# A change to a kernel

A Trainium2 kernel in Tile. Each change is traced through the code before it is run; then its result is given, and at the end why.

## The inputs

From the reference program:

~~~python
D_MODEL = 1024
BATCH = 1
SEQ = 1024
DEPTH = 1
PLE_DIM = 256
ATTN_HEADS = 8
ATTN_KV_HEADS = 2
ATTN_HEAD_DIM = 64
ATTN_GROUPS = ATTN_HEADS // ATTN_KV_HEADS
WINDOW = 128
ATTN_BLOCK = 128
ROPE_THETA = 10000.0
DN_HEADS = 4
DN_HEAD_DIM = 128
DN_CONV = 4
DN_CHUNK = 64
D_FF = 4 * D_MODEL
EPS = 1e-6
ATTN_Q = ATTN_HEADS * ATTN_HEAD_DIM
ATTN_KV = ATTN_KV_HEADS * ATTN_HEAD_DIM
DN_W = DN_HEADS * DN_HEAD_DIM
MIX_WIDTH = ATTN_Q + DN_W
SPLIT_SIZES = (ATTN_Q, ATTN_KV, ATTN_KV, DN_W, DN_W, DN_W, DN_W, DN_HEADS, DN_HEADS)
D_IN = sum(SPLIT_SIZES)
CONV_CH = 3 * DN_W
D_MIX = D_MODEL
POOL_WINDOWS = (2, 4, 8, 16)
POOL_GROUPS = len(POOL_WINDOWS)
POOL_CH = 64
POOL_WIDTH = POOL_GROUPS * POOL_CH
MAX_WIN = max(POOL_WINDOWS)
HGRN_WIDTH = D_MIX - POOL_WIDTH
HGRN_HEAD_DIM = 128
HGRN_HEADS = HGRN_WIDTH // HGRN_HEAD_DIM
CHUNK = 64
D_FF_2 = 4 * D_MODEL
RMS_EPS = 1e-5
IN_WIDTH = POOL_WIDTH + 4 * HGRN_WIDTH
_drawn_inputs = setup_inputs
def setup_inputs(seed=0):
    out = dict(first_inputs(seed))
    for name, value in second_inputs(seed + 1).items():
        if name != "x":
            out[name + "_2"] = value
    return out
def setup_inputs(seed=0):
    import zlib
    import numpy as np
    out = dict(_drawn_inputs(seed))
    spreads = {}
    factors = {'norm_mix': 3.431,
     'dn_norm': 5.731,
     'sinks': 64.0,
     'norm_mlp': 8.507,
     'norm_ple': 200.0,
     'p': 6.068,
     'w_ple_gate': 8.0,
     'w_ple_proj': 6.09}
    for name, (base, spread) in spreads.items():
        noise = np.random.default_rng([zlib.crc32(name.encode()), seed]).standard_normal(out[name].shape)
        drawn = base * np.exp(spread * noise) if base else spread * noise
        out[name] = __import__('jax').numpy.asarray(drawn.astype(out[name].dtype))
    for name, factor in factors.items():
        out[name] = (out[name] * factor).astype(out[name].dtype)
    return out
~~~

## The kernel

This version passes the check below. Parts that the changes do not touch are left out, as marked.

~~~python
import numpy as np
from contextlib import ExitStack
import concourse.bass as bass
import concourse.tile as tile
from concourse import mybir
from concourse._compat import with_exitstack
F32 = mybir.dt.float32
F32R = mybir.dt.float32r
I32 = mybir.dt.int32
ACTF = mybir.ActivationFunctionType
ALU = mybir.AluOpType
AX = mybir.AxisListType
S = 1024
D = 1024
KD = D // 128
H = 512
NC = S // 128
COLS = {}
_n = 0
for _name, _w in [
    ("norm_mix", 8), ("norm_mlp", 8), ("norm_ple", 8), ("norm_final", 8), ("norm_mix_2", 8),
    ("norm_mlp_2", 8), ("final_2", 8), ("conv", 48), ("dn_norm", 1), ("hgrn_g", 6), ("lb", 6),
# ... lines 23 to 26 left out
NSMALL = _n
CC = {}
# ... lines 29 to 35 left out
NCONST, NFIRST = _n, 256
TAPS = None
BK = {}
@with_exitstack
def block_kernel(ctx: ExitStack, tc: tile.TileContext, A):
    nc = tc.nc
    V, SC, G, PE = nc.vector, nc.scalar, nc.gpsimd, nc.tensor
    const = ctx.enter_context(tc.tile_pool(name="const", bufs=1))
    pt = ctx.enter_context(tc.tile_pool(name="pt", bufs=2))
    pw = ctx.enter_context(tc.tile_pool(name="pw", bufs=3))
    pu = ctx.enter_context(tc.tile_pool(name="pu", bufs=32))
    ph = ctx.enter_context(tc.tile_pool(name="ph", bufs=1))
    pd = ctx.enter_context(tc.tile_pool(name="pd", bufs=1))
    psm = ctx.enter_context(tc.tile_pool(name="psm", bufs=2, space=bass.MemoryType.PSUM))
    psx = ctx.enter_context(tc.tile_pool(name="psx", bufs=2, space=bass.MemoryType.PSUM))
    dram = ctx.enter_context(tc.tile_pool(name="dram", bufs=1, space=bass.MemoryType.DRAM))
    def tl(pool, tag, bufs, w=H, dt=F32):
        return pool.tile([128, w], dt, tag=tag, name=tag, bufs=bufs)
    def tt(tag):
        return tl(pt, tag, TBUFS[tag])
    def ty(i):
        return tl(ph, f"y{i}", NY[i])
    def tz():
        return tl(ph, "z", NZ)
    def tx():
        return tl(ph, "x", NX, H + 3)
    def td(role, lane, dt=F32):
        return tl(pd, f"{role}{lane}", 2 if role == "tmp" else 1, dt=dt)
    turn = [0, 0, 0]
    def nxt(i, n):
        turn[i] = (turn[i] + 1) % n
        return turn[i]
    def tr(dt=F32):
        i = nxt(0, 24)
        return td(ROLES[i // 3], i % 3, dt)
    def th(h, k):
        i = HTAGS[h][k]
        return tx()[:, 0:H] if i == "x" else tz() if i == "z" else ty(int(i))
    def tu():
        return pu.tile([128, H], F32R, tag="u", name="u")
    def mmps():
        return psm.tile([128, H], F32, tag="m", name="m")
    def axps(lane=None):
        lane = nxt(1, 3) if lane is None else lane
        return psx.tile([128, H], F32, tag=f"x{lane}", name=f"x{lane}")
    def sm(w, tag):
        return tl(pt, tag, 3, w)
    def tap(name, t):
        if TAPS is not None and name in TAPS:
            nc.sync.dma_start(out=TAPS[name], in_=t)
    smalls = const.tile([128, NSMALL], F32, name="smalls")
    nc.scalar.dma_start(out=smalls, in_=A["smalls"])
    consts = [const.tile([128, n], F32, name=f"consts{i}") for i, n in enumerate((NFIRST, NCONST - NFIRST))]
    def small(name, i=0, n=1):
        a = COLS[name][0] + i
        return smalls[:, a:a + n]
    def cst(name):
        a, b = CC[name]
        return consts[0][:, a:b] if b <= NFIRST else consts[1][:, a - NFIRST:b - NFIRST]
    ident, triu, slow = cst("ident"), cst("triu"), cst("slow")
    ones = const.tile([128, 128], F32, name="ones")
    V.memset(ones, 1.0)
    def mask(l):
        a = cst("masks")[:, l * 64:(l + 1) * 64].rearrange("p (n b) -> p n b", b=1 << l)
        return a.unsqueeze(1).to_broadcast([128, 4, 64 >> l, 1 << l])
    def b4(ap, n=4):
        return ap.unsqueeze(1).to_broadcast([128, n, 128])
    def g4(t, n=4):
        return t.rearrange("p (a b) -> p a b", a=n)
    def col4(ap3):
        return ap3.to_broadcast([128, ap3.shape[1], 128])
    def odd(t, l, n=1):
        if n == 1:
            return t.rearrange("p (n x b) -> p n x b", x=2, b=1 << l)[:, :, 1]
        return t.rearrange("p (c n x b) -> p c n x b", c=n, x=2, b=1 << l)[:, :, :, 1]
    def half4(t, l):
        return t[:, 0:256].rearrange("p (c n b) -> p c n b", c=4, b=1 << l)
    def hs(h):
        return slice(h * H, (h + 1) * H)
    def cs(c):
        return slice(c * 128, (c + 1) * 128)
    def split(src, hi, lo, eng=V):
        SC.copy(hi, src)
        eng.tensor_tensor(lo, src, hi.bitcast(F32), ALU.subtract)
    early = []
    def load_w(src, queue=nc.sync):
        if early and queue is nc.sync:
            return early.pop(0)
        raw = tl(pw, "wr", 2, 1024)[:, :src.shape[-1]]
        queue.dma_start(out=raw, in_=src)
        hi, lo = [tl(pw, t, 3, 1024, F32R)[:, :src.shape[-1]] for t in ("wh", "wl")]
        split(raw, hi, lo)
        return hi, lo
    def acc(ps, w, off, x):
        whi, wlo = w
        for k, (xh, xl) in enumerate(x):
            s = slice(off + k * 128, off + (k + 1) * 128)
            PE.matmul(ps, whi[:, s], xh, start=(k == 0), stop=False)
            PE.matmul(ps, whi[:, s], xl, start=False, stop=False)
            PE.matmul(ps, wlo[:, s], xh, start=False, stop=(k == len(x) - 1))
    def rsqrt(v, r, a):
        V.tensor_scalar(r.bitcast(I32), v.bitcast(I32), 1, None, ALU.arith_shift_right)
        V.tensor_scalar(r.bitcast(I32), r.bitcast(I32), -1.0, float(0x5F3759DF), ALU.mult, ALU.add)
        for _ in range(3):
            V.tensor_tensor(a, r, r, ALU.mult)
            V.scalar_tensor_tensor(a, v, -0.5, a, ALU.mult, ALU.mult)
            V.scalar_tensor_tensor(r, a, 1.5, r, ALU.add, ALU.mult)
        return r
    def rms(x, eps, r=None):
        a = tt("ac")
        SC.activation(a, x[0], ACTF.Square)
        for k in range(1, KD):
            sq = tt("sq")
            if r is not None and k % 2:
                G.tensor_tensor(sq, x[k], x[k], ALU.mult)
            else:
                SC.activation(sq, x[k], ACTF.Square)
            V.tensor_tensor(a, a, sq, ALU.add)
        yield
        ps = axps()
        for c in range(4):
            PE.matmul(ps[:, c:c + 1], a[:, cs(c)], ones[:, 0:1], start=True, stop=True)
        v, r, w = sm(4, "v4"), sm(4, "r4") if r is None else r, sm(4, "a4")
        V.tensor_scalar(v, ps[:, 0:4], 1.0 / D, eps, ALU.mult, ALU.add)
        rsqrt(v, r, w)
        return (yield from spread(r))
    def spread(r):
        d = tt("ac")
        V.tensor_tensor(g4(d), b4(ident), col4(r.unsqueeze(2)), ALU.mult)
        yield
        ps = axps()
        PE.matmul(ps, ones, d, start=True, stop=True)
        return ps
    def scaled(x, g, r):
        u = []
        for k in range(KD):
            f = tt("f")
            V.scalar_tensor_tensor(f, x[k], g[:, k:k + 1], r, ALU.mult, ALU.mult)
            hi, lo = tu(), tu()
            split(f, hi, lo, G if k % 2 else V)
            u.append((hi, lo))
        return u
    def normed(x, g, eps):
        return scaled(x, g, (yield from rms(x, eps)))
    def proj(u, srcs, evac, halves=(0, 1), head=0, tail=0, between=None, per=1):
        n = len(srcs)
        two = lambda a, b: [range(i, min(i + 2, b)) for i in range(a, b, 2)]
        steps = [(g, (h,)) for h in halves for g in two(0, head)]
        steps += [(g, halves) for g in two(head, n - tail)]
        steps += [(g, (h,)) for h in halves for g in two(n - tail, n)]
        for g, hv in steps:
            ws = [load_w(srcs[i]) for i in g]
            for h in hv:
                for i, w in zip(g, ws):
                    for m in range(per):
                        ps = mmps()
                        acc(ps, w, m * len(u[h]) * 128, u[h])
                        evac(i * per + m, h, ps)
                        tick()
                        yield
                if between is not None and h == 0 and g[-1] == n - 1:
                    between()
    def run(*tasks):
        for t in tasks:
            for _ in t:
                pass
    def value(task):
        while True:
            try:
                next(task)
            except StopIteration as e:
                return e.value
    beside = []
    def tick():
        for t in beside[:]:
            if next(t, "end") == "end":
                beside.remove(t)
    def aside(task):
        next(task)
        beside.append(task)
    def weave(tasks, fill=None, rate=1.0):
        tasks, live, due = list(tasks), {}, 0.0
        while tasks or live:
            for lane in range(3):
                if lane not in live and tasks:
                    live[lane] = tasks.pop(0)(lane)
                    break
# ... lines 223 to 226 left out
            while due >= 1:
                due -= 1
                if fill is not None:
                    next(fill, None)
        if fill is not None:
            run(fill)
    def mix_new(name):
        return {"d": dram.tile([D, S], F32, name=name), "u": {}, "done": set()}
    def mix_out(mix, i, h, f, direct):
        mix["done"].add((h, i))
        if direct:
            hi, lo = tu(), tu()
            split(f, hi, lo)
            mix["u"][h, i] = (hi, lo)
        else:
            nc.sync.dma_start(out=mix["d"][cs(i), hs(h)], in_=f)
    def mix_in(mix, h, rows):
        x = []
        for i in rows:
            if (h, i) not in mix["u"]:
                f = tt("f")
                nc.sync.dma_start(out=f, in_=mix["d"][cs(i), hs(h)])
                hi, lo = tu(), tu()
                split(f, hi, lo)
                mix["u"][h, i] = (hi, lo)
            x.append(mix["u"][h, i])
        return x
    def mixed(mix, h, rows):
        while not all((h, i) in mix["done"] for i in rows):
            yield
    def out_first(mix, rows, W, per, src, dst, *halves):
        n = [0]
        def ev(i, h, ps):
            n[0] += 1
            f = tt(("sq", "ac")[n[0] % 2])
            nc.sync.dma_start(out=f, in_=src[cs(i), hs(h)])
            V.tensor_tensor(f, ps, f, ALU.add)
            nc.sync.dma_start(out=dst[cs(i), hs(h)], in_=f)
        x = {}
        for h in halves:
            yield from mixed(mix, h, rows)
            x[h] = mix_in(mix, h, rows)
        yield from proj(x, W, ev, halves, per=per)
    def out_last(mix, rows, W, per, src, h):
        def ev(i, h, ps):
            x = th(h, i)
            nc.sync.dma_start(out=x, in_=src[cs(i), hs(h)])
            V.tensor_tensor(x, ps, x, ALU.add)
            hh[h][i] = x
        yield from mixed(mix, h, rows)
        yield from proj({h: mix_in(mix, h, rows)}, W, ev, (h,), per=per)
    def head_out(lane, new, o, eps, gcol, gate, mix, i, h, direct, row=None):
        sq = new()
        SC.activation(sq, o, ACTF.Square)
        v, r, a = sm(4, "hv"), sm(4, "hr"), sm(4, "ha")
        V.tensor_reduce(v, g4(sq), AX.X, ALU.add)
        if row is not None:
            V.tensor_tensor(v, v, row, ALU.mult)
            V.tensor_tensor(v, v, row, ALU.mult)
        V.tensor_scalar(v, v, 1.0 / 128, eps, ALU.mult, ALU.add)
        rsqrt(v, r, a)
        if row is not None:
            V.tensor_tensor(r, r, row, ALU.mult)
        G.tensor_tensor(g4(o), g4(o), col4(r.unsqueeze(2)), ALU.mult)
        yield
        ps = axps(lane)
        for c in range(4):
            PE.transpose(ps[:, cs(c)], o[:, cs(c)], ident)
        f = new()
        V.scalar_tensor_tensor(f, ps, gcol, gate, ALU.mult, ALU.mult)
        mix_out(mix, i, h, f, direct)
    class Parts(list):
        def __init__(self, f):
            self.f, self.task = f, [None, None]
        def __call__(self):
            def go(h):
                self.append((yield from self.f(h)))
            h = self.task.index(None)
            self.task[h] = go(h)
            aside(self.task[h])
        def __getitem__(self, h):
            if len(self) <= h:
                run(*self.task[:h + 1])
            return list.__getitem__(self, h)
    def norm(gname, eps):
        return Parts(lambda h: normed(hh[h], small(gname, 0, KD), eps))
    xs, hm = dram.tile([D, S], F32, name="xs"), dram.tile([D, S], F32, name="hm")
    hh = [[None] * KD, [None] * KD]
    mix = mix_new("mix1")
    xx, xg, u, Rs = [[], []], [[], []], [None, None], [None, None]
    r8 = const.tile([128, NC], F32, name="r8")
    def start(h):
        for k in range(KD):
            t = th(h, k)
            nc.sync.dma_start(out=t, in_=A["xT"][cs(k), hs(h)])
            xx[h].append(t)
        for k in range(KD):
            hi, lo, g = tu(), tu(), small("norm_mix", k)
            SC.activation(hi, xx[h][k], ACTF.Copy, scale=g)
            V.scalar_tensor_tensor(lo, xx[h][k], g, hi.bitcast(F32), ALU.mult, ALU.subtract)
            xg[h].append((hi, lo))
        Rs[h] = td("b", 1 + h)
        SC.copy(Rs[h], value(rms(xx[h], 1e-6, r8[:, 4 * h:4 * h + 4])))
    early += [load_w(A["w_in"][16 + i], nc.scalar) for i in range(2)]
    nc.scalar.dma_start(out=consts[0], in_=A["consts"][:, 0:NFIRST])
    start(0)
    nc.scalar.dma_start(out=consts[1], in_=A["consts"][:, NFIRST:])
    ba = const.tile([128, 64], F32, name="ba")
    ba3 = ba.rearrange("p (c x) -> p c x", c=NC)
    wba = const.tile([128, 128], F32R, name="wba")
    w3 = wba.rearrange("p (k c) -> p k c", k=KD)
    rawba = td("tmp", 2)[:, 0:64]
    nc.scalar.dma_start(out=rawba, in_=A["w_ba"])
    r3 = rawba.rearrange("p (k c) -> p k c", k=KD)
    SC.copy(w3[:, :, 0:8], r3)
    V.tensor_tensor(w3[:, :, 8:16], r3, w3[:, :, 0:8].bitcast(F32), ALU.subtract)
    def gates_in(h):
        ps = mmps()
        for k in range(KD):
            for i in range(2):
                PE.matmul(ps[0:16, :], w3[:, k], xg[h][k][i], start=(k == 0 and i == 0), stop=(k == KD - 1 and i == 1))
        baF = td("tmp", h)
        SC.copy(baF[0:16, :], ps[0:16, :])
        baT = axps()
        for c in range(4):
            PE.matmul(baT[:, c * 8:c * 8 + 8], baF[0:16, cs(c)], cst("sel")[0:16, :], start=True, stop=True)
        V.tensor_tensor(
            ba3[:, 4 * h:4 * h + 4], baT[:, 0:32].rearrange("p (c x) -> p c x", c=4),
            r8[:, 4 * h:4 * h + 4].unsqueeze(2).to_broadcast([128, 4, 8]), ALU.mult,
        )
    def attn_in():
        cosT, sinT = [td("a", 0), td("a", 1)], [td("a", 2), td("b", 0)]
        dst = [td(r, i) for r in "cdeg" for i in range(3)]
        dst = [dst[2 * i:2 * i + 2] for i in range(6)]
        def rope_in(h):
            for t, n in ((cosT, "cos"), (sinT, "sin")):
                nc.scalar.dma_start(out=t[h], in_=A[n][:, hs(h)])
                G.tensor_tensor(t[h], t[h], Rs[h], ALU.mult)
        def ev(i, h, ps):
            x = td("tmp", nxt(2, 3))
            SC.activation(x, ps, ACTF.Copy, scale=0.125 if i < 4 else 1.0)
            pp = axps()
            d = dst[i][h]
            if i < 5:
                PE.matmul(pp, cst("perm"), x, start=True, stop=True)
                t = tt("r")
                V.tensor_tensor(t, pp, sinT[h], ALU.mult)
                G.tensor_tensor(x, x, cosT[h], ALU.mult)
                G.tensor_tensor(d, x, t, ALU.add)
            else:
                for c in range(4):
                    PE.transpose(pp[:, cs(c)], x[:, cs(c)], ident)
                V.tensor_tensor(g4(d), g4(pp), col4(r8[:, 4 * h:4 * h + 4].unsqueeze(2)), ALU.mult)
        rope_in(0)
        t = proj(xg, [A["w_in"][16 + i] for i in range(6)], ev, head=6)
        for i in range(XB):
            next(t)
# ... lines 384 to 387 left out
        gates_in(0)
        u[0] = scaled(xx[0], small("norm_mix", 0, KD), Rs[0])
        run(t)
        gates_in(1)
        u[1] = scaled(xx[1], small("norm_mix", 0, KD), Rs[1])
        return dst[:4], dst[4], dst[5]
    qkv = attn_in()
    def c3(name, w=32):
        t = const.tile([128, w], F32, name=name)
        return t, t.rearrange("p (c x) -> p c x", x=4)
# ... lines 398 to 403 left out
    xa, xa3, zz, z2 = dec[:, 0:32], dec3[:, 0:8], gg, neg
    V.tensor_tensor(xa3, ba3[:, :, 4:8], small("dt_bias", 0, 4).unsqueeze(1).to_broadcast([128, NC, 4]), ALU.add)
    ea = const.tile([128, 4], F32, name="ea")
    SC.activation(ea, small("a_log", 0, 4), ACTF.Exp)
# ... lines 408 to 421 left out
    ps = axps()
# ... lines 423 to 483 left out
    tails = const.tile([128, 36], F32, name="tails")
# ... lines 485 to 488 left out
        def ev(i, h, ps):
            if i == 3:
                SC.activation(z, ps, ACTF.Sigmoid)
                V.tensor_tensor(z, ps, z, ALU.mult)
                return
            x = tx()
            tail = tails[:, (j * 3 + i) * 3:(j * 3 + i) * 3 + 3]
            SC.copy(x[:, 3:], ps)
            G.tensor_copy(x[:, 0:3], tail)
            if h == 0:
                G.tensor_copy(tail, x[:, H:])
            cw = lambda tp: small("conv", (i * 4 + j) * 4 + tp)
            t = ty(i)
            SC.activation(t, x[:, 3:], ACTF.Copy, scale=cw(3))
            for s in (1, 2, 3):
                V.scalar_tensor_tensor(t, x[:, 3 - s:3 - s + H], cw(3 - s), t, ALU.mult, ALU.add)
            r = tt("r")
            SC.activation(r, t, ACTF.Sigmoid)
            G.tensor_tensor(t, t, r, ALU.mult)
            y.append(t)
        return (y, z), proj(u, [A["w_in"][4 * j + i] for i in range(4)], ev, (h,))
    states = {}
    def delta(lane, j, h, y, z):
# ... lines 512 to 519 left out
        ps = axps(lane)
# ... lines 521 to 535 left out
        ps = axps(lane)
        PE.matmul(ps, slow, gt, start=True, stop=True)
# ... lines 538 to 541 left out
        ps = axps(lane)
        for c in range(4):
            PE.matmul(ps[:, cs(c)], kF[:, cs(c)], kF[:, cs(c)], start=True, stop=True)
        U = td("b", lane)
# ... lines 546 to 548 left out
        ps = axps(lane)
# ... lines 550 to 554 left out
        ps = axps(lane)
        for c in range(4):
            PE.transpose(ps[:, cs(c)], U[:, cs(c)], ident)
        L = td("c", lane)
        SC.copy(L, ps)
        X = td("d", lane)
        Y = td("a", lane)
# ... lines 562 to 565 left out
        for l in range(1, 5):
# ... lines 567 to 569 left out
            Y, T = td("a", lane), td("b", lane)
# ... lines 571 to 578 left out
        for l in range(5, 7):
# ... lines 580 to 582 left out
            Y, T = td("a", lane), td("b", lane)
# ... lines 584 to 601 left out
            for e, o in at:
                V.tensor_scalar(g4(X)[e, :, o], pz[e, :4 * b].rearrange("p (c n) -> p c n", c=4), -1.0, None, ALU.mult)
            yield
        ps = axps(lane)
        for c in range(4):
            PE.transpose(ps[:, cs(c)], kF[:, cs(c)], ident)
        nkg, kd = td("b", lane), td("a", lane)
        V.tensor_tensor(g4(nkg), g4(ps), col4(sl(neg3)), ALU.mult)
        V.tensor_tensor(g4(kd), g4(ps), col4(sl(ekd3)), ALU.mult)
        yield
        ps = axps(lane)
        for c in range(4):
            PE.transpose(ps[:, cs(c)], vF[:, cs(c)], ident)
        vr = td("tmp", lane)
        V.tensor_tensor(g4(vr), g4(ps), col4(kn.unsqueeze(2)), ALU.mult)
        ps = axps(lane)
        for c in range(4):
# ... lines 619 to 622 left out
        ps = axps(lane)
        for c in range(4):
            PE.matmul(ps[:, cs(c)], X[:, cs(c)], vr[:, cs(c)], start=True, stop=True)
        un = td("g", lane)
        V.tensor_tensor(g4(un), g4(ps), col4(bb.unsqueeze(2)), ALU.mult)
        st = states.get(j)
        c1 = 1 if st is None else 0
        pq = axps(lane)
        for c in range(4):
            yield
            if st is not None:
                PE.matmul(pq[:, cs(c)], qF[:, cs(c)], st, start=True, stop=True)
                pv = axps(lane)
                PE.matmul(pv[:, 0:128], wT[:, cs(c)], st, start=True, stop=True)
                V.scalar_tensor_tensor(un[:, cs(c)], pv[:, 0:128], bb[:, c:c + 1], un[:, cs(c)], ALU.mult, ALU.add)
            pk = axps(lane)
            PE.matmul(pk[:, 0:128], kd[:, cs(c)], un[:, cs(c)], start=True, stop=True)
            if st is None:
                st = tl(ph, f"S{j}", 1, 128)
                SC.copy(st, pk[:, 0:128])
            else:
                V.scalar_tensor_tensor(st, st, dl3[:, c0 + c, j:j + 1], pk[:, 0:128], ALU.mult, ALU.add)
        states[j] = st
        yield
        po = axps(lane)
        for c in range(4):
            PE.matmul(po[:, cs(c)], aT[:, cs(c)], un[:, cs(c)], start=True, stop=True)
        o = td("tmp", lane)
        if c1:
            SC.copy(o[:, 0:128], po[:, 0:128])
        r = slice(c1 * 128, H)
        V.tensor_tensor(g4(o[:, r], 4 - c1), g4(pq[:, r], 4 - c1), col4(eG3[:, c0 + c1:c0 + 4, j:j + 1]), ALU.mult)
        V.tensor_tensor(o[:, r], o[:, r], po[:, r], ALU.add)
        yield from head_out(lane, lambda: td("tmp", lane), o, 1e-6, small("dn_norm"), z, mix, 4 + j, h, h == 1 or j >= 2, qs)
    i_ = {}
    def delta_ins(*jh):
        for j, h in jh:
            x, t = delta_in(j, h)
            yield from t
            i_[j, h] = x
    def after(fill, key, make):
        def task(lane):
            while key not in i_:
                next(fill, None)
            yield from make(lane, *i_.pop(key))
        return task
    run(delta_ins((0, 0)))
    weave([lambda lane, n=n, kv=kv: attn(lane, *qkv, n, kv) for n in range(NC) for kv in range(2)],
          delta_ins((1, 0), (2, 0)), RA)
    order = [(j, h) for h in range(2) for j in range(4)]
    un = norm("norm_mlp", 1e-6)
    wa, wb = [[A["w_o"][4 * p + i] for i in range(4)] for p in range(2)]
    def fills():
        yield from delta_ins(*order[3:])
        yield from out_first(mix, range(4), wa, 2, A["xT"], hm, 0, 1)
        yield from out_last(mix, range(4, 8), wb, 2, hm, 0)
        un()
    fill = fills()
    weave([after(fill, jh, lambda lane, *x, jh=jh: delta(lane, *jh, *x)) for jh in order], fill, R1)
    run(out_last(mix, range(4, 8), wb, 2, hm, 1))
    un()
    def taph(name):
        for h in range(2):
            for k in range(KD):
                tap(f"{name}{h}{k}", hh[h][k])
    def mlp(u, up, dn, between, before=None):
        for g in range(8):
            hid = [[], []]
            def ev(i, h, ps):
                hi, lo = tr(F32R), tr(F32R)
                hid[h].append((hi, lo))
                r = tt("r")
                SC.activation(r, ps, ACTF.Relu)
                V.tensor_tensor(r, r, r, ALU.mult)
                split(r, hi, lo)
            run(proj(u, [up[4 * g + i] for i in range(4)], ev, head=UP_HEAD if g == 0 else 0))
            both = [((p,), (0, 1)) for p in range(2)]
            if g == 7 and before is not None:
                before()
            if g == 7:
                both = [((0, 1), (h,)) for h in range(2)]
            for ps_, hv in both:
                for p in ps_:
                    ws = [load_w(dn[4 * g + 2 * p + i]) for i in range(2)]
                    for h in hv:
                        for i in range(2):
                            for m2 in range(2):
                                m = (2 * p + i) * 2 + m2
                                ps = mmps()
                                acc(ps, ws[i], m2 * 512, hid[h])
                                V.tensor_tensor(hh[h][m], hh[h][m], ps, ALU.add)
                                tick()
                if hv == (0,):
                    between()
    taph("h1_")
    pp_ = [[], []]
    wp = []
    def ple_in():
        def part(src):
            raw, hi, lo = ty(2), tr(F32R), tr(F32R)
            nc.sync.dma_start(out=raw, in_=src)
            split(raw, hi, lo)
            return hi, lo
        for h in range(2):
            pp_[h] += [part(A["pT"][cs(k), hs(h)]) for k in range(2)]
            wp.extend(part(A["w_proj"][2 * h + i]) for i in range(2))
    ug = norm("norm_ple", 1e-6)
    mlp(un, A["w_up"], A["w_down"], ug, ple_in)
    ug()
    taph("h2_")
    def ple_ev(i, h, ps):
        r = tt("r")
        SC.activation(r, ps, ACTF.Sigmoid)
        p2_ = axps()
        acc(p2_, wp[i // 2], (i % 2) * 256, pp_[h])
        V.tensor_tensor(r, r, p2_, ALU.mult)
        G.tensor_tensor(hh[h][i], hh[h][i], r, ALU.add)
    gfm = const.tile([128, KD], F32, name="gfm")
    V.tensor_tensor(gfm, small("norm_final", 0, KD), small("norm_mix_2", 0, KD), ALU.mult)
    g2 = const.tile([128, KD], F32, name="g2")
    V.tensor_tensor(g2, small("norm_final", 0, KD), small("norm_final", 0, KD), ALU.mult)
    v, rr, vw = [const.tile([128, 16], F32, name=f"ms{i}") for i in range(3)]
    def norms(h):
        sums = [tt("ac"), tt("ac")]
        for k in range(KD):
            sq = tt("sq")
            SC.activation(sq, hh[h][k], ACTF.Square)
            for i, a in enumerate(sums):
                g = g2[:, k:k + 1] if i else 1.0
                if k:
                    V.scalar_tensor_tensor(a, sq, g, a, ALU.mult, ALU.add)
                else:
                    V.tensor_scalar(a, sq, g, None, ALU.mult)
        yield
        ps = axps()
        for i, a in enumerate(sums):
            for c in range(4):
                PE.matmul(ps[:, 4 * i + c:4 * i + c + 1], a[:, cs(c)], ones[:, 0:1], start=True, stop=True)
# ... lines 761 to 763 left out
        V.scalar_tensor_tensor(v2, v1, 1e-5, v2, ALU.mult, ALU.add)
        now = slice(4, 16) if h else slice(0, 4)
        rsqrt(v[:, now], rr[:, now], vw[:, now])
        return scaled(hh[h], gfm, (yield from spread(rr[:, 4 * h:4 * h + 4])))
    def keep():
        for h in range(2):
            r = yield from spread(rr[:, 8 + 4 * h:12 + 4 * h])
            for k in range(KD):
                V.scalar_tensor_tensor(hh[h][k], hh[h][k], small("norm_final", k), r, ALU.mult, ALU.mult)
                nc.scalar.dma_start(out=xs[cs(k), hs(h)], in_=hh[h][k])
                if k % KEEP == KEEP - 1:
                    yield
    u = Parts(norms)
    run(proj(ug, [A["w_gate"][i] for i in range(KD)], ple_ev, head=GATE_HEAD, tail=GATE_TAIL, between=u))
    u()
    lbs = const.tile([128, 6], F32, name="lbs")
    lbm = const.tile([128, 6], F32, name="lbm")
# ... lines 781 to 789 left out
    def pool_in():
        x = [[tr(), tr()], [tr(), tr()]]
        def ev(i, h, ps):
            SC.copy(x[i][h], ps)
        return x, ev
    def pool_mix(lane, x):
        def add(s, h, w, r=slice(0, 128)):
            o = ty(nxt(2, 3))
            (G if h else V).tensor_tensor(o[r, w:], s[h][r, w:], s[h][r, :H - w], ALU.add)
            if h:
                G.tensor_tensor(o[r, 0:w], s[1][r, 0:w], s[0][r, H - w:], ALU.add)
            else:
                G.tensor_copy(o[r, 0:w], s[0][r, 0:w])
            return o
        for i in range(2):
            s = [add(x[i], h, 1) for h in range(2)]
            for w in (2, 4) if i else ():
                s = [add(s, h, w) for h in range(2)]
            yield
            o = []
            for h in range(2):
                t = add(s, h, 8 if i else 2, slice(64, 128))
                SC.copy(t[0:64, :], s[h][0:64, :])
                o.append(t)
                f = 0 if h else 16
                V.scalar_tensor_tensor(t[:, f:], t[:, f:], small("pool_inv", i), x[i][h][:, f:], ALU.mult, ALU.subtract)
                if f:
# ... lines 817 to 827 left out
        def ev(i, h, ps):
            q, f, k, vT, g = t[h]
            if i == 1:
                SC.activation(k, ps, ACTF.Sigmoid, scale=-1.0)
                SC.activation(f, ps, ACTF.Sigmoid)
                G.tensor_scalar(k, k, lbm[:, j:j + 1], None, ALU.mult)
                G.tensor_scalar(f, f, lbm[:, j:j + 1], lbs[:, j:j + 1], ALU.mult, ALU.add)
            elif i == 2:
                e = ty(0)
                SC.copy(e, ps)
                pp = axps()
                for c in range(4):
                    PE.transpose(pp[:, cs(c)], e[:, cs(c)], ident)
                SC.copy(vT, pp)
            else:
                d = g if i else q
                SC.activation(d, ps, ACTF.Sigmoid)
                V.tensor_tensor(d, ps, d, ALU.mult)
        return t, ev
    states2 = {}
    def hgrn(lane, j, h, q, f, k, vT, g, direct):
        sc = tx()[:, 0:H]
        ps = axps(lane)
# ... lines 851 to 855 left out
        for l in range(7):
# ... lines 857 to 864 left out
            elif l < TOP2:
                for c in range(4):
                    PE.matmul(ps[:, c * 64:c * 64 + 64], k[:, cs(c)], odd(q[:, cs(c)], l), start=True, stop=True)
                V.copy_predicated(odd(sc, l, 4), mask(l).bitcast(I32), half4(ps, l))
            else:
                at = [(slice(i, i + b), slice(i + b, i + 2 * b)) for i in range(0, 128, 2 * b)]
                for e, o in at:
                    for c in range(4):
                        PE.matmul(ps[e, c * b:c * b + b], g4(k)[:, c, e], g4(q)[:, c, o], start=True, stop=True)
                    SC.copy(g4(sc)[e, :, o], ps[e, :4 * b].rearrange("p (c n) -> p c n", c=4))
            yield
            nb = H // (2 * b)
# ... lines 877 to 881 left out
        ps = axps(lane)
        for c in range(4):
            PE.transpose(ps[:, cs(c)], k[:, cs(c)], ident)
        kT = ty(lane)
        SC.copy(kT, ps)
# ... lines 887 to 891 left out
        for c in range(4):
            states.append(st)
            new = S4[:, cs(c)]
            if st is None:
                V.tensor_copy(new, pk[:, cs(c)])
            else:
                V.scalar_tensor_tensor(new, st, f[:, c * 128 + 127:c * 128 + 128], pk[:, cs(c)], ALU.mult, ALU.add)
            st = new
# ... lines 900 to 902 left out
        for c in range(4):
            PE.matmul(po[:, cs(c)], sc[:, cs(c)], vT[:, cs(c)], start=True, stop=states[c] is None)
            if states[c] is not None:
                PE.matmul(po[:, cs(c)], q[:, cs(c)], states[c], start=False, stop=True)
        o = ty(lane)
        SC.copy(o, po)
        yield from head_out(lane, lambda: ty(lane), o, 1e-5, small("hgrn_g", j), g, mix, 2 + j, h, direct)
    i_ = {}
    def ins(pool, *js, head=0):
# ... lines 912 to 916 left out
        for j in js:
# ... lines 918 to 920 left out
            evs += [(ev, i) for i in range(4)]
        first = 0 if pool else 2 + 4 * js[0]
        return proj(u, [A["w_in_2"][first + n] for n in range(len(evs))],
                    lambda n, h, ps: evs[n][0](evs[n][1], h, ps), head=head)
    t = ins(True, 0, head=IN2_HEAD)
    for _ in t:
        if len(u) == 2 and not beside:
            aside(keep())
            break
    run(t)
    un = norm("norm_mlp_2", 1e-5)
    wa, wb = [A["w_out_2a"][i] for i in range(8)], [A["w_out_2b"][i] for i in range(2)]
    def fills2():
        for j in range(1, 6):
            yield from ins(False, j)
            done.add(j)
        yield from out_first(mix, range(6), wa, 1, xs, hm, 0, 1)
    done = {0}
    def task2(lane, j, h):
        while j not in done:
            next(fill, None)
        yield from hgrn(lane, j, h, *i_.pop((j, h)), j >= 4)
    fill = fills2()
    tasks = [lambda lane, j=j, h=h: task2(lane, j, h) for j in range(6) for h in range(2)]
    tasks.insert(POOL_AT, lambda lane: pool_mix(lane, *i_.pop("pool")))
    weave(tasks, fill, R5)
    run(out_last(mix, range(6, 8), wb, 4, hm, 0))
    un()
    run(out_last(mix, range(6, 8), wb, 4, hm, 1))
    un()
    taph("h5_")
    def final(h):
        r = yield from rms(hh[h], 1e-5)
        for k in range(KD):
            t = hh[h][k]
            V.scalar_tensor_tensor(t, t, small("final_2", k), r, ALU.mult, ALU.mult)
            (nc.sync, nc.scalar)[k % 2 if h else 0].dma_start(out=A["out"][cs(k), hs(h)], in_=t)
    mlp(un, A["w_up_2"], A["w_down_2"], lambda: aside(final(0)))
    run(final(1))
    taph("h6_")
NX, NY, NZ = 3, (4, 3, 3), 5
HTAGS = "xxx0z121", "000zzz21"
XB = 5
TOP2 = 5
ROLES = ("a", "b", "c", "d", "e", "g", "tmp", "tmp")
R5, R1 = 0.9, 0.35
POOL_AT = 2
KEEP = 2
RA = 0.1
WO_TAIL, UP_HEAD, GATE_HEAD, GATE_TAIL, IN2_HEAD = 4, 4, 4, 4, 6
TBUFS = {"sq": 2, "ac": 2, "r": 2, "f": 2}
def _consts():
    c = np.zeros((128, NCONST), np.float32)
    i = np.arange(128)
    def put(name, v):
        c[: v.shape[0], CC[name][0]:CC[name][0] + v.shape[1]] = v
    put("ident", np.eye(128))
    put("triu", i[:, None] <= i[None, :])
    put("slow", i[:, None] > i[None, :])
    put("perm", (i[:, None] ^ 32) == i[None, :])
    ms = []
    for l in range(5):
        n = np.arange(64) >> l
        ms.append((i[:, None] >> l) == 2 * n[None, :])
    put("masks", np.concatenate(ms, 1))
    prev = np.where(i[None, :] > i[:, None], 0.0, -1e30)
    cur = np.where(i[None, :] <= i[:, None], 0.0, -1e30)
    put("amask", np.concatenate([prev, cur], 1))
    put("sel", (np.arange(16)[:, None] % 8) == np.arange(8)[None, :])
    first = np.zeros((128, 32))
    for t in range(2):
        for half in range(2):
            win = (2, 4, 8, 16)[2 * t + half]
            first[half * 64:half * 64 + 64, t * 16:(t + 1) * 16] = 1.0 / np.minimum(np.arange(16) + 1, win)
    put("pool_first", first)
    return c
def _rope():
    inv = (1.0 / (np.float32(10000.0) ** (np.arange(32, dtype=np.float32) * np.float32(2.0 / 64)))).astype(np.float32)
    ang = (np.arange(S, dtype=np.float32)[:, None] * inv[None, :]).astype(np.float32).astype(np.float64)
    cos, sin = np.cos(ang).T.astype(np.float32), np.sin(ang).T.astype(np.float32)
    return np.concatenate([cos] * 4, 0), np.concatenate([-sin, sin] * 2, 0)
def _pack(w):
    k, n = w.shape
    return w.reshape(k // 128, 128, n // 128, 128).transpose(2, 1, 0, 3).reshape(n // 128, 128, k)
def _pack_part(w, per):
    k, n = w.shape
    w = w.reshape(k // 128, 128, n // 128 // per, per, 128).transpose(2, 1, 3, 0, 4)
    return w.reshape(n // 128 // per, 128, per * k)
def _pack_down(w):
    return w.reshape(8, 4, 128, 4, 2, 128).transpose(0, 3, 2, 4, 1, 5).reshape(32, 128, 1024)
def _cols(v):
    return v.reshape(-1, 128).T
def _arrays(x, p, norm_mix, w_in, conv_w, a_log, dt_bias, dn_norm, sinks, w_o, norm_mlp, w_up, w_down,
            norm_ple, w_ple_gate, w_ple_proj, norm_final, norm_mix_g_2, w_in_2, pool_w_2, pool_scale_2,
            hgrn_lb_logits_2, hgrn_norm_g_2, w_out_2, norm_mlp_g_2, w_up_2, w_down_2, final_norm_g_2):
    a = {}
    a["xT"] = x[0].T
    a["pT"] = p[0, 0].T
    w = w_in[0]
    q, k, v = w[:, 0:512], w[:, 512:640], w[:, 640:768]
    dq, dk, dv, dz = (w[:, 768 + 512 * i:768 + 512 * (i + 1)] for i in range(4))
# ... lines 1022 to 1026 left out
    cols += [k, v]
    a["w_in"] = _pack(np.concatenate(cols, 1))
    a["w_ba"] = w[:, 2816:2824].reshape(8, 128, 8).transpose(1, 0, 2).reshape(128, 64)
    wo = w_o[0]
# ... lines 1031 to 1033 left out
    a["w_o"] = np.concatenate([_pack_part(t, 2) for t in (np.concatenate(rows, 0), wo[512:])], 0)
    a["w_up"], a["w_down"] = _pack(w_up[0]), _pack_down(w_down[0])
    a["w_gate"] = _pack(w_ple_gate[0])
    a["w_proj"] = w_ple_proj[0].reshape(2, 128, 4, 2, 128).transpose(2, 1, 3, 0, 4).reshape(4, 128, 512)
# ... lines 1038 to 1042 left out
    a["w_out_2a"], a["w_out_2b"] = _pack_part(w_out_2[0][:768], 1), _pack_part(w_out_2[0][768:], 4)
    a["w_up_2"], a["w_down_2"] = _pack(w_up_2[0]), _pack_down(w_down_2[0])
    bd = np.zeros((128, 256), np.float32)
    for t in range(2):
        for half in range(2):
            s = slice(half * 64, half * 64 + 64)
            bd[s, t * 128 + half * 64:t * 128 + half * 64 + 64] = pool_w_2[0, 2 * t + half]
    a["pool_w"] = bd
    conv = conv_w[0].reshape(4, 12, 128).transpose(2, 1, 0).reshape(128, 48)
    rep = lambda t: np.broadcast_to(t.reshape(1, -1), (128, t.size))
    inv = np.zeros((128, 2), np.float32)
    inv[:64, 0], inv[64:, 0], inv[:64, 1], inv[64:, 1] = 1 / 2, 1 / 4, 1 / 8, 1 / 16
# ... lines 1055 to 1062 left out
def kernel(**inputs):
    import concourse.bacc as bacc
    from concourse.bass_utils import run_bass_kernel_spmd
    arrays = _arrays(**{n: np.asarray(v) for n, v in inputs.items()})
    nc = bacc.Bacc("TRN2", target_bir_lowering=False, num_devices=1)
    aps = {n: nc.dram_tensor(f"in_{n}", a.shape, F32, kind="ExternalInput").ap() for n, a in arrays.items()}
    aps["out"] = nc.dram_tensor("out_0", (D, S), F32, kind="ExternalOutput").ap()
    with tile.TileContext(nc) as tc:
        block_kernel(tc, aps)
    r = run_bass_kernel_spmd(nc, [{f"in_{n}": a for n, a in arrays.items()}], core_ids=[0])
    return np.ascontiguousarray(r.results[0]["out_0"].T).reshape(1, S, D)
~~~

## The check

Each version is built for the chip and then run in the instruction-level simulator with its race detector on. The run must end, and the outputs must be finite and agree with the reference within bounds. A version can fail by a data race, a semaphore race, a deadlock, NaN or inf, wrong values, a read of memory that it has not written, or a refusal by the build. The simulator fills memory that was never written with NaN and refuses most reads of bytes that still belong to an earlier tile. Tile gives a tile its slot at its first write; tiles of one tag take their slots in the order in which the code first writes them, while other ready work may be reordered; a deadlock over slots is found when the kernel is built. The race detector takes semaphore waits and drains, with what follows from them, as order. Queue order serves between TensorE's matmuls and transposes, except in the row-tile case below; on another engine it does not order a compute instruction's write after an earlier compute instruction's read, whatever the distance. It also counts as data races, when nothing orders them, two engines on one PSUM bank and 32-partition quadrant, reads included; two matmuls from different row tiles of one tiling mode into one bank and quadrant; and two Pool instructions in which different Q7 cores both read or both write the same 16 partitions, the cores being counted from each operand's start partition. A wait on an engine's compute instruction covers its earlier compute instructions. Most reads of SBUF or PSUM bytes last written under another tensor's name are refused, padding included.

## Change 1, to the kernel above

~~~diff
--- before.py
+++ after.py
@@ -118,13 +118,15 @@
         SC.copy(hi, src)
         eng.tensor_tensor(lo, src, hi.bitcast(F32), ALU.subtract)
     early = []
-    def load_w(src, queue=nc.sync):
+    def load_w(src, queue=nc.sync, parts=1):
         if early and queue is nc.sync:
             return early.pop(0)
-        raw = tl(pw, "wr", 2, 1024)[:, :src.shape[-1]]
-        queue.dma_start(out=raw, in_=src)
-        hi, lo = [tl(pw, t, 3, 1024, F32R)[:, :src.shape[-1]] for t in ("wh", "wl")]
-        split(raw, hi, lo)
+        n = src.shape[-1]
+        raw, hi, lo = [tl(pw, t, b, 1024, dt)[:, :n] for t, b, dt in (("wr", 2, F32), ("wh", 3, F32R), ("wl", 3, F32R))]
+        for i in range(parts):
+            s = slice(i * n // parts, (i + 1) * n // parts)
+            queue.dma_start(out=raw[:, s], in_=src[:, s])
+            split(raw[:, s], hi[:, s], lo[:, s])
         return hi, lo
     def acc(ps, w, off, x):
         whi, wlo = w
@@ -142,10 +144,12 @@
             V.scalar_tensor_tensor(r, a, 1.5, r, ALU.add, ALU.mult)
         return r
     def rms(x, eps, r=None):
-        a = tt("ac")
+        w = x[0].shape[-1]
+        n = w // 128
+        a = tt("ac")[:, 0:w]
         SC.activation(a, x[0], ACTF.Square)
         for k in range(1, KD):
-            sq = tt("sq")
+            sq = tt("sq")[:, 0:w]
             if r is not None and k % 2:
                 G.tensor_tensor(sq, x[k], x[k], ALU.mult)
             else:
@@ -153,17 +157,18 @@
             V.tensor_tensor(a, a, sq, ALU.add)
         yield
         ps = axps()
-        for c in range(4):
+        for c in range(n):
             PE.matmul(ps[:, c:c + 1], a[:, cs(c)], ones[:, 0:1], start=True, stop=True)
-        v, r, w = sm(4, "v4"), sm(4, "r4") if r is None else r, sm(4, "a4")
-        V.tensor_scalar(v, ps[:, 0:4], 1.0 / D, eps, ALU.mult, ALU.add)
-        rsqrt(v, r, w)
+        v, r, t = sm(4, "v4")[:, 0:n], sm(4, "r4")[:, 0:n] if r is None else r, sm(4, "a4")[:, 0:n]
+        V.tensor_scalar(v, ps[:, 0:n], 1.0 / D, eps, ALU.mult, ALU.add)
+        rsqrt(v, r, t)
         return (yield from spread(r))
     def spread(r):
-        d = tt("ac")
-        V.tensor_tensor(g4(d), b4(ident), col4(r.unsqueeze(2)), ALU.mult)
-        yield
-        ps = axps()
+        n = r.shape[-1]
+        d = tt("ac")[:, 0:n * 128]
+        V.tensor_tensor(g4(d, n), b4(ident, n), col4(r.unsqueeze(2)), ALU.mult)
+        yield
+        ps = axps()[:, 0:n * 128]
         PE.matmul(ps, ones, d, start=True, stop=True)
         return ps
     def scaled(x, g, r):
@@ -320,6 +325,8 @@
             t = th(h, k)
             nc.sync.dma_start(out=t, in_=A["xT"][cs(k), hs(h)])
             xx[h].append(t)
+            if h == 0 and k == EK:
+                early.append(load_w(A["w_in"][17]))
         for k in range(KD):
             hi, lo, g = tu(), tu(), small("norm_mix", k)
             SC.activation(hi, xx[h][k], ACTF.Copy, scale=g)
@@ -327,9 +334,10 @@
             xg[h].append((hi, lo))
         Rs[h] = td("b", 1 + h)
         SC.copy(Rs[h], value(rms(xx[h], 1e-6, r8[:, 4 * h:4 * h + 4])))
-    early += [load_w(A["w_in"][16 + i], nc.scalar) for i in range(2)]
+    w = load_w(A["w_in"][16], nc.scalar, EP)
+    start(0)
+    early.insert(0, w)
     nc.scalar.dma_start(out=consts[0], in_=A["consts"][:, 0:NFIRST])
-    start(0)
     nc.scalar.dma_start(out=consts[1], in_=A["consts"][:, NFIRST:])
     ba = const.tile([128, 64], F32, name="ba")
     ba3 = ba.rearrange("p (c x) -> p c x", c=NC)
@@ -685,7 +693,7 @@
         for h in range(2):
             for k in range(KD):
                 tap(f"{name}{h}{k}", hh[h][k])
-    def mlp(u, up, dn, between, before=None):
+    def mlp(u, up, dn, parts, done, before=None):
         for g in range(8):
             hid = [[], []]
             def ev(i, h, ps):
@@ -696,24 +704,26 @@
                 V.tensor_tensor(r, r, r, ALU.mult)
                 split(r, hi, lo)
             run(proj(u, [up[4 * g + i] for i in range(4)], ev, head=UP_HEAD if g == 0 else 0))
-            both = [((p,), (0, 1)) for p in range(2)]
-            if g == 7 and before is not None:
-                before()
-            if g == 7:
-                both = [((0, 1), (h,)) for h in range(2)]
-            for ps_, hv in both:
+            if g < 7:
+                steps = [((p,), (0, 1), slice(0, H)) for p in range(2)]
+            else:
+                steps = [((0, 1), (h,), s) for h, s in parts]
+                if before is not None:
+                    before()
+            for n, (ps_, hv, s) in enumerate(steps):
                 for p in ps_:
                     ws = [load_w(dn[4 * g + 2 * p + i]) for i in range(2)]
                     for h in hv:
+                        x = [(hi[:, s], lo[:, s]) for hi, lo in hid[h]]
                         for i in range(2):
                             for m2 in range(2):
-                                m = (2 * p + i) * 2 + m2
-                                ps = mmps()
-                                acc(ps, ws[i], m2 * 512, hid[h])
-                                V.tensor_tensor(hh[h][m], hh[h][m], ps, ALU.add)
+                                t = hh[h][(2 * p + i) * 2 + m2][:, s]
+                                ps = mmps()[:, s]
+                                acc(ps, ws[i], m2 * 512, x)
+                                V.tensor_tensor(t, t, ps, ALU.add)
                                 tick()
-                if hv == (0,):
-                    between()
+                if g == 7:
+                    done(n)
     taph("h1_")
     pp_ = [[], []]
     wp = []
@@ -727,8 +737,7 @@
             pp_[h] += [part(A["pT"][cs(k), hs(h)]) for k in range(2)]
             wp.extend(part(A["w_proj"][2 * h + i]) for i in range(2))
     ug = norm("norm_ple", 1e-6)
-    mlp(un, A["w_up"], A["w_down"], ug, ple_in)
-    ug()
+    mlp(un, A["w_up"], A["w_down"], [(h, slice(0, H)) for h in range(2)], lambda n: ug(), ple_in)
     taph("h2_")
     def ple_ev(i, h, ps):
         r = tt("r")
@@ -949,14 +958,17 @@
     run(out_last(mix, range(6, 8), wb, 4, hm, 1))
     un()
     taph("h5_")
-    def final(h):
-        r = yield from rms(hh[h], 1e-5)
-        for k in range(KD):
-            t = hh[h][k]
+    parts = [(0, slice(0, H)), (1, slice(0, 256)), (1, slice(256, H))]
+    def final(n):
+        h, s = parts[n]
+        x = [t[:, s] for t in hh[h]]
+        r = yield from rms(x, 1e-5)
+        for k, t in enumerate(x):
             V.scalar_tensor_tensor(t, t, small("final_2", k), r, ALU.mult, ALU.mult)
-            (nc.sync, nc.scalar)[k % 2 if h else 0].dma_start(out=A["out"][cs(k), hs(h)], in_=t)
-    mlp(un, A["w_up_2"], A["w_down_2"], lambda: aside(final(0)))
-    run(final(1))
+            queue = nc.scalar if n == 2 and k % 2 else nc.sync
+            queue.dma_start(out=A["out"][cs(k), h * H + s.start:h * H + s.stop], in_=t)
+    mlp(un, A["w_up_2"], A["w_down_2"], parts, lambda n: aside(final(n)))
+    run(*beside)
     taph("h6_")
 NX, NY, NZ = 3, (4, 3, 3), 5
 HTAGS = "xxx0z121", "000zzz21"
@@ -966,6 +978,7 @@
 R5, R1 = 0.9, 0.35
 POOL_AT = 2
 KEEP = 2
+EP, EK = 2, 6
 RA = 0.1
 WO_TAIL, UP_HEAD, GATE_HEAD, GATE_TAIL, IN2_HEAD = 4, 4, 4, 4, 6
 TBUFS = {"sq": 2, "ac": 2, "r": 2, "f": 2}
~~~

### Trace

1. Hunks in order.
- `load_w`: new `parts` argument. `raw`, `hi`, `lo` (tags wr 2, wh 3, wl 3) are taken together, with the DMA and `split` done per column slice.
- `rms`: width taken from `x[0]`. Tags ac, sq, v4, r4, a4 are sliced, with n = w//128 column matmuls.
- `spread`: n from `r.shape[-1]`, with tag ac and the psx bank sliced.
- `start`: at h = 0, k = EK = 6, appends `load_w(A["w_in"][17])` to `early`.
- Prologue: `load_w(A["w_in"][16], nc.scalar, 2)`, then `start(0)`, then `early.insert(0, w)`, then the DMAs of `consts[0]` and `consts[1]`.
- `mlp`: arguments `parts` and `done`; group 7 runs over (h, column slice) steps using `mmps()[:, s]`.
- First `mlp` call: two full-width parts, `done` = `ug()`.
- `final(n)`: three parts, widths 512, 256, 256, then `run(*beside)`.
- Constants `EP, EK = 2, 6`.

2. `load_w` with parts = 2, n = 1024: i = 0 gives slice 0:512 and i = 1 gives 512:1024. Together they cover the tile. Each `split` reads `raw[:, s]` just after its own DMA wrote it, writes `hi[:, s]` on ScalarE, then `lo[:, s]` on VectorE from `hi[:, s]`. With parts = 1 the slice is 0:n, the old behaviour. A 512-wide `w_proj` source is not loaded through here. Slots go at first write and each tile is written raw, hi, lo in turn, as before. This closes on `s = slice(i * n // parts, (i + 1) * n // parts)`.

3. Does `early` hand out the right weights? The first call has queue `nc.scalar`, so it loads panel 16. In `start(0)` at k = 6 `early` is empty, so `if early and queue is nc.sync` is false and panel 17 is loaded and appended. Then `early.insert(0, w)` gives [16, 17]. `proj` in `attn_in` asks for `A["w_in"][16 + i]`, i = 0 and 1, and pops them in that order. Two wr slots and three wh/wl slots hold both pairs. No other `load_w` occurs inside `start(0)`. The order is correct.

4. Prologue order against what `start(0)` reads. The last line of `start` is `SC.copy(Rs[h], value(rms(xx[h], 1e-6, r8[:, 4 * h:4 * h + 4])))`, and `value` drives the generator to its end, so `spread` is traced inside `start(0)`.
- `small("norm_mix", k)` reads `smalls`, filled by `nc.scalar.dma_start(out=smalls, in_=A["smalls"])` far above: written.
- `ones` is written by `V.memset(ones, 1.0)`: written.
- `r8[:, 0:4]` is written by `rsqrt` before `spread` reads it: written.
- `ident` is read by `V.tensor_tensor(g4(d, n), b4(ident, n), col4(r.unsqueeze(2)), ALU.mult)`. Who writes it?

5. `ident` is `cst("ident")`, a slice of `consts[0]` or `consts[1]`. The list comprehension that builds `consts` only calls `const.tile`; it issues no DMA. The two writers are `nc.scalar.dma_start(out=consts[0], in_=A["consts"][:, 0:NFIRST])` and the same for `consts[1]`. After the change both stand below `start(0)`. The `CC` table is left out, yet it does not matter which tile holds `ident`: neither has been written when `spread` is traced. In the version before, the `consts[0]` DMA stood above `start(0)`.

6. Could the dependency tracker place the DMA ahead of that read? Dependencies follow the access history in code order. With the read first and the DMA second, the pair is a write after a read, so the DMA is held behind the VectorE product, and no edge makes the product wait for the data. Every schedule that respects the edges reads the 128 identity columns before any byte has been written. The tile also has no slot from a first write at that point. The bytes are fresh memory, NaN in the simulator, so the read is of unwritten memory. Were it let through, d = NaN and `PE.matmul(ps, ones, d)` would spread NaN into `Rs[0]`; the read itself comes first.

7. Width changes elsewhere. `rms` with w = 256: n = 2, `ps[:, 0:2]`, `v`, `r`, `t` sliced to 2 columns. `spread` has n = 2, d is 256 wide, and `ps` is 256 wide, one matmul within one bank. In `start`, `r8[:, 0:4]` gives n = 4. `norms` and `keep` pass 4-column slices, giving n = 4. Shapes agree.

8. `mlp` group 7 of the second call: steps are (0, 0:512), (1, 0:256), (1, 256:512). For the last, `mmps()[:, 256:512]` is 256 fp32 inside one bank. The first matmul has start at k = 0 and clears the bank's bits, with only that group open in it, as the Trainium skill's PSUM page describes for a zero region. Both p panels are loaded per step, and m runs 0 to 7, so each column is added once. For groups 0 to 6, s = 0:512 and p = 0, 1 over both halves, as before.

9. `done(n)`: in the first call `ug()` runs at n = 0 and 1, replacing `between` and the later call. In the second, `aside(final(n))` runs after each slice is complete. `final(1)` reads `hh[1]` columns 0:256 while the third step writes 256:512, so the regions are disjoint. It advances by `tick()` and ends after two. `run(*beside)` unpacks the remaining `final(2)` and drains it. Output slices 0:512, 512:768, 768:1024 cover each row block once.

10. Weighing. The `early` list, the split widths, the three-part tail and the PSUM slices all trace cleanly. The prologue reorder does not: `spread` in `start(0)` consumes `ident` before either `consts` DMA is in the code. It is met at the start of the kernel and on every schedule. The forecast is a refused read of never-written memory, with NaN as the less likely label for the same fault.

Verdict before the run: it reads memory that it has not written, or goes out of bounds (chance of passing: 3 in 100).

### Result

The version read memory that it had not written, or went out of bounds.

~~~text
RuntimeError: Attempt to read data for sbuf tensor consts0_83 (id: 7) accessed memory that's uninitialized
~~~

## Trying a fix

Steps 4 to 6 of the trace found this fault. The tensor that the message names, `consts0_83`, is `consts[0]`, so `ident` lies below `NFIRST`. Only the DMA of `consts[0]` must come before the read of `ident` in `start(0)`; that of `consts[1]` also followed `start(0)` in the passing version.

~~~diff
--- before.py
+++ after.py
@@ -336,7 +336,7 @@
         SC.copy(Rs[h], value(rms(xx[h], 1e-6, r8[:, 4 * h:4 * h + 4])))
     w = load_w(A["w_in"][16], nc.scalar, EP)
+    nc.scalar.dma_start(out=consts[0], in_=A["consts"][:, 0:NFIRST])
     start(0)
     early.insert(0, w)
-    nc.scalar.dma_start(out=consts[0], in_=A["consts"][:, 0:NFIRST])
     nc.scalar.dma_start(out=consts[1], in_=A["consts"][:, NFIRST:])
     ba = const.tile([128, 64], F32, name="ba")
~~~

The DMA of `consts[0]` is now in the code before `spread` reads `ident`, so the product waits for it. The split load, panel 17 inside `start` and the three-part tail all stay. No tile or slot is added. What remains is a fault the first one hid, in the 256-wide `final` parts or the sliced PSUM tiles; their widths and slots recount cleanly, so a pass is likely. Chance of passing: 91 in 100.

The patched version passed the check.

The run confirms that the DMA of `consts[0]` above `start(0)` removes the refused read; the patched version was not run on a chip. The patch cures the fault. It gives up only the part of the change that issued this DMA after the code of `start(0)`. It could also stand inside `start`, for `h == 0`, after the loads of `xT` and before `value(rms(...))`.

## Why change 1 failed

The deciding rule comes from Tile's tracking: a write traced after a read is held behind it, so the read gets no wait on the data. The check refuses most reads of bytes never written, this one included. Before the change the DMA stood above `start(0)`, so the product in `spread` waited for it.

A chip would be harmed too (not run): by the code order, the product would multiply whatever SBUF held before the constants arrive. `Rs[0]`, which the rotary tables and `scaled` use, would then be wrong.

The trace in hindsight. Steps 4 to 6 decided it. Step 5 left open which tile holds `ident`, because `CC` is not printed; the message settles it, since the product in `spread` is the one read of a `consts` tile inside `start(0)`. Step 6's remark that the tile "has no slot from a first write" rested on the general rule and no run confirms it. The NaN spread there was offered only as the fallback and was not run. The recounts hold: `early` is [16, 17], `n` is 2 for the 256-wide parts, and m runs 0 to 7. The patched version keeps the split load, the `early` order and the three-part tail, and it passed.

To carry over. When a load is moved past a call in traced code, list everything the call reads down to the generators it drives to the end, including views made earlier such as `ident`, and confirm that each one's writer still comes before that read in the traced order, above the call or inside it.
